# A change to a kernel

A Trainium2 kernel in raw Bass. Each change is traced through the code before it is run; then its result is given, and at the end why.

## The inputs

From the reference program:

~~~python
D_MODEL = 1024
BATCH = 1
SEQ = 256
DEPTH = 2
POOL_WINDOWS = (2, 4, 8, 16)
N_POOL_GROUPS = len(POOL_WINDOWS)
POOL_WIDTH = D_MODEL // 2
POOL_GROUP = POOL_WIDTH // N_POOL_GROUPS
POOL_OUT_GROUP = D_MODEL // N_POOL_GROUPS
ATTN_HEADS = 8
HEAD_DIM = 64
ATTN_WIDTH = ATTN_HEADS * HEAD_DIM
MOBA_BLOCK = 256
MOBA_TOPK = 3
Q_CHUNK = 16
N_BRANCHES = 2
IN_WIDTH = POOL_WIDTH + 3 * ATTN_WIDTH + N_BRANCHES * D_MODEL
PEER_HEADS = 8
PEER_NKEYS = 128
PEER_EXPERTS = PEER_NKEYS * PEER_NKEYS
PEER_QDIM = 256
PEER_HALF = PEER_QDIM // 2
PEER_TOPK = 16
TOKEN_CHUNK = 128
EPS = 1e-6
kernel_name = "hybrid_pool_moba_peer_trunk"
_drawn_inputs = setup_inputs
def setup_inputs(seed: int = 0) -> dict:
    key = jax.random.key(seed)
    ks = jax.random.split(key, 14)
    f = jnp.float32
    nrm = lambda k_, shape, s: jax.random.normal(k_, shape, f) * s
    return {
        "x": nrm(ks[0], (BATCH, SEQ, D_MODEL), 1.0),
        "mix_norm": 1.0 + nrm(ks[1], (DEPTH, D_MODEL), 0.02),
        "w_in": nrm(ks[2], (DEPTH, D_MODEL, IN_WIDTH), D_MODEL ** -0.5),
        "w_pool": nrm(ks[3], (DEPTH, N_POOL_GROUPS, POOL_GROUP, POOL_OUT_GROUP), POOL_GROUP ** -0.5),
        "pool_scale": 1.0 + nrm(ks[4], (DEPTH, D_MODEL), 0.02),
        "w_attn_up": nrm(ks[5], (DEPTH, ATTN_WIDTH, D_MODEL), ATTN_WIDTH ** -0.5),
        "w_out": nrm(ks[6], (DEPTH, D_MODEL, D_MODEL), D_MODEL ** -0.5),
        "ffn_norm": 1.0 + nrm(ks[7], (DEPTH, D_MODEL), 0.02),
        "peer_wq": nrm(ks[8], (DEPTH, D_MODEL, PEER_HEADS * PEER_QDIM), D_MODEL ** -0.5),
        "peer_keys": nrm(ks[9], (DEPTH, 2, PEER_NKEYS, PEER_HALF), PEER_HALF ** -0.5),
        "peer_u": nrm(ks[10], (DEPTH, PEER_EXPERTS, D_MODEL), D_MODEL ** -0.5),
        "peer_v": nrm(ks[11], (DEPTH, PEER_EXPERTS, D_MODEL), PEER_HEADS ** -0.5),
        "final_norm": 1.0 + nrm(ks[12], (D_MODEL,), 0.02),
    }
def setup_inputs(seed=0):
    import zlib
    import numpy as np
    out = dict(_drawn_inputs(seed))
    spreads = {}
    factors = {}
    for name, (base, spread) in spreads.items():
        noise = np.random.default_rng([zlib.crc32(name.encode()), seed]).standard_normal(out[name].shape)
        drawn = base * np.exp(spread * noise) if base else spread * noise
        out[name] = __import__('jax').numpy.asarray(drawn.astype(out[name].dtype))
    for name, factor in factors.items():
        out[name] = (out[name] * factor).astype(out[name].dtype)
    return out
~~~

## The kernel

This version passes the check below. Parts that the changes do not touch are left out, as marked.

~~~python
from contextlib import ExitStack
from math import ceil
import numpy as np
import concourse.bass as bass
from concourse import mybir
F32 = mybir.dt.float32
U32 = mybir.dt.uint32
ALU = mybir.AluOpType
ACT = mybir.ActivationFunctionType
AX = mybir.AxisListType
P = 128
S = 256
NT = S // P
D = 1024
KC = D // P
HEADS, DH = 8, 64
# ... lines 17 to 19 left out
AW = HEADS * DH
NA = AW // P
PH, NK, TOPK = 8, 128, 16
# ... lines 23 to 31 left out
CHUNK_TICKS = (5, 6, 7, 8, 9, 10, 12, 13, 14, 15, 17, 18, 20, 21, 23, 24, 25, 26, 31, 32.5, 34, 35.5,
               42, 45, 48, 51, 54, 57, 60, 63)
EASY = range(29, 46)
CW = 256
CHUNK = KC * CW
UPW = 512
C_Q, C_K, C_V, C_P, C_GATE = 0, 2, 4, 6, 8
C_UP = C_GATE + 8
C_OUT = C_UP + 2
C_PQ = C_OUT + 4
CHUNKS = C_PQ + 8
W_SLOTS = 2
HELD = 12
# ... lines 45 to 50 stand in the diff
TICKS = HK // 2
DIAGS = 3
COLS = 16
NEVER = 1 << 30
DMA_SCRATCH = 2048
OUTS = 4
# ... lines 57 to 73 stand in the diff
        c[:, C_SHORT + g * REACH:C_SHORT + (g + 1) * REACH] = w / np.minimum(np.arange(REACH) + 1, w)
    return c
def weight_chunks(w_in, w_attn_up, w_out, peer_wq):
    depth = w_in.shape[0]
    def cut(w, width):
# ... lines 79 to 81 left out
    return np.concatenate([cut(w_in, CW), cut(w_attn_up, UPW), cut(w_out, CW), cut(peer_wq, CW)], axis=1)
def sides(mix_norm, ffn_norm, peer_keys):
    depth = mix_norm.shape[0]
    gains = np.stack([mix_norm, ffn_norm], axis=1).reshape(depth, 2 * KC, P).transpose(0, 2, 1)
    return np.concatenate([peer_keys.transpose(0, 3, 1, 2).reshape(depth, P, KEYS), gains], axis=2)
def gain_rows(ffn_norm, pool_scale, final_norm):
    depth = ffn_norm.shape[0]
    rows = np.stack([ffn_norm, pool_scale, np.broadcast_to(final_norm, ffn_norm.shape)], axis=1)
    return rows.reshape(depth, G_ROWS, P)
def build(nc, consts, chunks, uv, x, side, rows, w_pool, pool_scale, out):
    depth = side.shape[0]
    windows = depth * NT
    with ExitStack() as ctx:
        def sb(name, shape, dt=F32):
            return ctx.enter_context(nc.sbuf_tensor(name, shape, dt))
        def sem(name):
            return ctx.enter_context(nc.semaphore(name))
        cst = sb("cst", [P, C_END])
        ident = cst[:, C_ID:C_ID + P]
        iota16 = cst[:, C_IOTA:C_IOTA + TOPK]
        xs = sb("xs", [P, NT * D])
        tok = sb("tok", [P, D])
        hT = sb("hT", [P, KC, P])
# ... lines 105 to 111 stand in the diff
        carry = sb("carry", [P, NG * REACH])
        carried = carry[:, :].rearrange("p (g n) -> p g n", n=REACH)
        v_sb = sb("v_sb", [P, NT * AW])
        kT = sb("kT", [P, NA, P])
        mix = sb("mix", [P, NG * (REACH + P)])
# ... lines 117 to 119 left out
        stat = sb("stat", [P, 2, 3])
# ... lines 121 to 136 left out
        buf1 = sb("buf1", [P, 2 * D])
        gates = buf1[:, :]
        pqT = score = buf1[:, :].rearrange("p (a n) -> p a n", a=NHP)
        buf2 = sb("buf2", [P, HEADS * S])
        soft = softT = buf2[:, :].rearrange("p (h n) -> p h n", h=HEADS)
        later_kT = soft[:, HEAD_PAIRS[-1][0]:HEAD_PAIRS[-1][1] + 1:2, :]
        tmp = junk = buf2[:, 0:D]
        rinv_all = buf2[:, 0:P]
# ... lines 145 to 150 stand in the diff
        arg = sb("arg", [P, 2])
        th = sb("th", [P, 2])
        wgt = sb("wgt", [P, COLS])
        diag = sb("diag", [P, DIAGS, P])
        gelu_bias = sb("gelu_bias", [P, 1])
        banks = [ctx.enter_context(nc.psum_tensor(f"bank{i}", [P, BANK], F32)) for i in range(6)]
        ybank = [ctx.enter_context(nc.psum_tensor(f"ybank{i}", [P, BANK], F32)) for i in range(2)]
        row_landed = [sem(f"row_landed{i}") for i in range(RING)]
# ... lines 159 to 164 stand in the diff
        side_in = sem("side_in")
        gains_in = sem("gains_in")
        scale_in = sem("scale_in")
        wpool_in = sem("wpool_in")
        out_in = sem("out_in")
        w_used = sem("w_used")
        bank_full = sem("bank_full")
        a_done, v_done = sem("a_done"), sem("v_done")
        ssq_done = sem("ssq_done")
        rinv_done = sem("rinv_done")
        root_done = sem("root_done")
        rinv_copied = sem("rinv_copied")
# ... lines 177 to 181 left out
        merged_done = sem("merged_done")
# ... lines 183 to 190 left out
        dot_done = sem("dot_done")
# ... lines 192 to 194 left out
        dve_summed = sem("dve_summed")
        pe_summed = sem("pe_summed")
        x_final = sem("x_final")
# ... lines 198 to 203 stand in the diff
            return buf2[:, t * D:(t + 1) * D]
        def blocks(b):
# ... lines 206 to 216 stand in the diff
            return query_tick(w, h) + (2 if w else 1.5)
        def head_tick(w, h, step):
# ... lines 219 to 225 stand in the diff
                return ()
            return (1,) if t in shared else (0, 1)
        def rows_on_vector(t):
# ... lines 229 to 239 left out
        def streamed(mixes, stream_row):
            running = [[mix, -NEVER] for mix in mixes]
            advance(running, -1)
            for t in range(windows * TICKS):
                for r in range(2):
# ... lines 245 to 254 stand in the diff
        def read(w, name):
            done = reads[job[w, name]]
            return done, sum(d is done for d in reads[:job[w, name] + 1])
        def claimed(pe, w, name, reader):
            n = len(reads)
            job[w, name] = n
            reads.append(reader)
            if n >= len(banks):
                done = reads[n - len(banks)]
                pe.wait_ge(done, sum(d is done for d in reads[:n - len(banks) + 1]))
            return banks[n % len(banks)]
        def everywhere(pe, w, row, name):
            for n in range(2):
# ... lines 268 to 272 left out
                ins.then_inc(bank_full, 1)
        def tensor_mix(pe, w):
            tile, layer = w % NT, w // NT
            sources = tile + 1
            def claim(name, reader):
                return claimed(pe, w, name, reader)
# ... lines 279 to 311 stand in the diff
                for m in range(2):
                    if m:
                        yield due(c + 1)
                    wt = weights(c + m)
                    for k in range(KC):
                        ins = pe.matmul(b[:, m * CW:(m + 1) * CW], hT[:, k, :], wt[k][:, :],
                                        start=(k == 0), stop=(k == KC - 1))
                    if m == 0:
                        through(c, ins)
                freed[w, c + 1] = filled(name, ins)
            def cols_by(c, name, n, reader=a_done):
                yield due(c)
                b = claim(name, reader)
                for m in range(n):
                    if m:
                        through(c + m - 1, ins)
                        yield due(c + m)
                    wt = weights(c + m)
                    for half in range(2):
                        lo = half * P
                        for k in range(KC):
                            if c == C_Q and m == half == 0 and k % 4 == 0:
                                pe.wait_ge(*read(w, f"h{k // 4}"))
# ... lines 335 to 340 stand in the diff
                    for k in ks:
                        if r == 0 and k in (4, 6):
                            pe.wait_ge(*read(w, f"g{k // 2 - 1}"))
                        ins = pe.matmul(b[:, 0:P], wt[k][:, r * P:(r + 1) * P], hT[:, k, :],
                                        start=(k == 0), stop=(k == KC - 1))
                    return ins
                def scores(r, b):
                    pe.wait_ge(*read(w, f"pq0{'ab'[r]}"))
                    filled(f"score0{'ab'[r]}", pe.matmul(b[:, 0:NK], pqT[:, r, :], keysT[:, r, :],
                                                         start=True, stop=True))
                filled("pq0a", side(0, claim("pq0a", a_done), range(KC)))
                a_scores, b = claim("score0a", a_done), claim("pq0b", a_done)
                side(1, b, range(4))
# ... lines 354 to 360 stand in the diff
                pe.wait_ge(x_in[w], 16)
            else:
# ... lines 363 to 375 stand in the diff
                for m, hd in enumerate(heads):
                    o, c = (hd % 2) * DH, hd // 2
                    for s in range(sources):
                        its = later_kT[o:o + DH, c // 2, (c % 2) * P:(c % 2 + 1) * P] if s else kT[o:o + DH, c, :]
                        ins = pe.matmul(b[:, m * S + s * P:m * S + (s + 1) * P], qT[o:o + DH, c, :], its,
# ... lines 381 to 385 left out
            if tile == 0 and layer:
                pe.wait_ge(gains_in, 16 * (layer + 1))
# ... lines 388 to 399 left out
            pe.wait_ge(*read(w, "p"))
            pe.wait_ge(wpool_scaled, layer + 1)
            for n in range(2):
                b = claim(f"pool{n}", v_done)
                for j in range(4):
                    g, lo = 2 * n + j // 2, (j % 2) * P
# ... lines 406 to 410 left out
            pe.wait_ge(*read(w, "soft3"))
# ... lines 412 to 420 left out
            for n in range(2):
                yield due(C_UP + n)
                if n == 0:
                    pe.wait_ge(*read(w, "o"))
                wt, b = weights(C_UP + n, UPW), claim(f"up{n}", v_done)
# ... lines 426 to 430 left out
            for n in range(OUTS):
# ... lines 432 to 434 left out
                wt, b = weights(C_OUT + n), claim(f"out{n}", x_mixed)
                for k in range(KC):
                    if n == 0 and k % 4 == 0:
                        pe.wait_ge(merged_done, 2 * w + k // 4 + 1)
# ... lines 439 to 448 left out
            pe.wait_ge(*read(w, "g0"))
            if tile == 0:
                pe.wait_ge(side_in, 16 * (layer + 1))
            if w == 0:
                first_query()
            else:
# ... lines 455 to 461 stand in the diff
                pe.wait_ge(*read(w, f"pq{h}"))
                b = claim(f"score{h}", a_done)
                for r in range(2):
# ... lines 465 to 470 stand in the diff
            everywhere(pe, windows, G_FINAL, "final")
        def tensor_row(pe, t, r):
            w, n = t // TICKS, t % TICKS
            if n == r == 0:
                pe.wait_ge(x_final, 2 * w)
            last = w == windows - 1
            if last and n == TICKS // 2 and r == 0:
                pe.wait_ge(x_mixed, OUTS * windows)
# ... lines 479 to 491 left out
        def scalar_mix(act, w):
            tile, layer = w % NT, w // NT
            width = (tile + 1) * P
            def copy_out(name, dst, view=blocks, func=ACT.Copy, scale=1.0):
                act.activation(dst, view(filled_bank(act, w, name)), func, scale=scale).then_inc(a_done, 1)
            def flat(b):
                return b[:, :]
            def first(n):
                return lambda b: b[:, 0:n * P].rearrange("p (k n) -> p k n", n=P)
# ... lines 501 to 513 stand in the diff
                    act.wait_ge(expert_ready, experts_of(w - 1, 2 * c + 1))
                copy_out(f"gate{c}", gates[:, c * BANK:(c + 1) * BANK], flat, ACT.Tanh, 0.5)
            def exps(n):
                for hd in HEAD_PAIRS[n]:
                    act.wait_ge(smax_done, HEADS * w + HEAD_ORDER.index(hd) + 1)
                    act.activation(soft[:, hd, 0:width], soft[:, hd, 0:width], ACT.Exp, bias=smax[:, hd:hd + 1],
                                   accum_out=ssum[:, hd:hd + 1]).then_inc(exp_done, 1)
            def normalise(lo):
                act.wait_ge(srec_done, w + 1)
                for hd in range(lo, lo + 2):
                    act.activation(soft[:, hd, 0:width], soft[:, hd, 0:width], ACT.Copy,
                                   scale=srec[:, hd:hd + 1]).then_inc(soft_done, 1)
            def soft_out(n):
                copy_out(f"soft{n}", softT[:, 2 * n:2 * n + 2, 0:width],
# ... lines 528 to 550 stand in the diff
            exps(1)
            yield when(w, 15)
            if tile:
                act.wait_ge(carry_made, layer + 1)
                act.activation(reached[:, :, 0:REACH], carried, ACT.Copy)
# ... lines 556 to 558 left out
            act.activation(reached[:, :, REACH:], blocks(filled_bank(act, w, "p")), ACT.Copy).then_inc(p_copied, 1)
# ... lines 560 to 585 left out
            copy_out("o", oT[:, :, :])
            yield when(w, 26)
            gate(3)
            yield when(w, 30)
# ... lines 590 to 596 stand in the diff
            turned(1)
            yield when(w, 40.5)
            turned(2)
            yield when(w, 41)
# ... lines 601 to 607 stand in the diff
                copy_out("pq0a", pqT[:, 0:1, :], first(1))
                root(1)
                copy_out("score0a", score[:, 0:1, :], first(1), scale=stat[:, 1, 2:3])
                copy_out("pq0b", pqT[:, 1:2, :], first(1))
                copy_out("score0b", score[:, 1:2, :], first(1), scale=stat[:, 1, 2:3])
            else:
                root(1)
            for h in range(0 if w else 1, PH):
                yield score_tick(w, h) - (0 if w else 0.5)
                copy_out(f"pq{h}", pqT[:, 2 * h:2 * h + 2, :], first(2))
                yield score_tick(w, h) + (1 if w else 0.5)
# ... lines 619 to 624 stand in the diff
                           accum_out=gsum[:, 0:1]).then_inc(top_exp, 1)
        def scalar_tops(act, w):
            for h in range(0 if w else 1, PH):
# ... lines 628 to 633 left out
        def scalar_row(act, t, r):
            w, n = t // TICKS, t % TICKS
            c = (2 * t + r) % COLS
            if n % (TOPK // 2) == r == 0:
                act.wait_ge(prob_ready, PH * w + n // (TOPK // 2) + 1)
            act.wait_ge(dot_done, 2 * t + r + 1)
# ... lines 640 to 657 left out
            act.activation(diag[:, nth % DIAGS, :], ident, ACT.Copy, scale=wgt[:, c:c + 1]).then_inc(diag_done, 1)
        steps = [0]
        def step(ins):
            ins.then_inc(dve_step, 1)
            steps[0] += 1
# ... lines 663 to 669 stand in the diff
            dve.reciprocal(mean, mean).then_inc(rinv_done, 1)
        def vector_mix(dve, w):
            tile, layer = w % NT, w // NT
            width = (tile + 1) * P
            def bank(name):
                return filled_bank(dve, w, name)
# ... lines 676 to 700 left out
            def maximum():
                dve.tensor_scalar(cmax[:, :], cv[:, 0:1], -1.0, None, ALU.mult).then_inc(cmax_done, 1)
            def sum_search(h, eight):
                cand = score[:, 2 * h:2 * h + 2, :].rearrange("p a k -> p (a k)")
                if eight == 0:
                    all_sums(cand.rearrange("p (i j) -> p i j", i=TOPK), TOPK)
                    if PH * w + h:
                        dve.wait_ge(top_exp, PH * w + h)
# ... lines 709 to 723 left out
            def experts(h, lo, n):
# ... lines 725 to 728 left out
                dve.tensor_scalar(expert[:, h * TOPK + lo:h * TOPK + lo + n], picked[:, 0, these],
                                  float(layer * EXPERTS), None, ALU.add).then_inc(expert_ready, 1)
            def one_hot(h):
                return score[:, 2 * h:2 * h + 2, :].rearrange("p a (k i) -> p (a k) i", i=TOPK)
            def first_experts():
                for r in range(2):
                    dve.wait_ge(*read(w, f"score0{'ab'[r]}"))
# ... lines 736 to 744 left out
            def weigh_heads(h):
                mine = prob[:, h * TOPK:(h + 1) * TOPK]
                dve.wait_ge(top_exp, PH * w + h + 1)
# ... lines 748 to 771 stand in the diff
                b = bank(f"qk{n}")
                for m, hd in enumerate(heads):
                    slope = 2.0 ** (-8.0 * (hd + 1) / HEADS)
                    ins = dve.scalar_tensor_tensor(
                        out=soft[:, hd, 0:width], in0=cst[:, C_SHORT - width:C_SHORT],
                        scalar=slope, in1=b[:, m * S:m * S + width], op0=ALU.mult, op1=ALU.add)
                ins.then_inc(v_done, 1)
                dve.wait_ge(*read(w, f"qk{n}"))
# ... lines 780 to 795 left out
            if tile == 0:
                for g, wide in enumerate(WINDOWS):
                    lo = REACH - wide + 1
# ... lines 799 to 802 left out
            for g, wide in enumerate(WINDOWS):
                lo = REACH - wide + 1
                ins = dve.scalar_tensor_tensor(out=mT[:, g, :], in0=reached[:, g, lo:lo + P], scalar=1.0 / wide,
                                               in1=b[:, g * P:(g + 1) * P], op0=ALU.mult, op1=ALU.subtract)
            ins.then_inc(v_done, 1)
            if tile == 0:
                yield when(w, 18)
                dve.wait_ge(wpool_in, 16 * (layer + 1))
# ... lines 811 to 831 left out
            for n in range(2):
# ... lines 833 to 836 left out
                dve.scalar_tensor_tensor(out=tmp[:, cols], in0=gates[:, D + n * BANK:D + (n + 1) * BANK], scalar=1.0,
                                         in1=bank(f"up{n}")[:, :], op0=ALU.add, op1=ALU.mult).then_inc(v_done, 1)
                settle(dve)
                dve.wait_ge(*read(w, f"up{n}"))
                dve.tensor_tensor(merged[:, cols], merged[:, cols], tmp[:, cols], ALU.add).then_inc(merged_done, 1)
            for n in range(OUTS):
                yield when(w, 33 + 1.5 * n)
                part = x_of(tile)[:, n * CW:(n + 1) * CW]
                dve.scalar_tensor_tensor(out=part, in0=bank(f"out{n}")[:, 0:CW], scalar=0.5, in1=part,
                                         op0=ALU.mult, op1=ALU.add).then_inc(x_mixed, 1)
            yield when(w, 42)
            if w == 0:
                dve.wait_ge(x_mixed, OUTS)
                dve.scalar_tensor_tensor(out=tmp, in0=x_of(tile), scalar=1.0, in1=x_of(tile), op0=ALU.mult,
                                         op1=ALU.mult, accum_out=stat[:, 1, 0:1]).then_inc(ssq_done, 1)
# ... lines 852 to 864 left out
            for h in range(0 if w else 1, PH):
                yield head_tick(w, h, 0) - 0.5
                dve.wait_ge(*read(w, f"score{h}"))
# ... lines 868 to 877 left out
                pick_side(1, 0, TOPK, one_hot(h))
                experts(h, 0, TOPK)
                weigh_heads(h)
# ... lines 881 to 888 stand in the diff
                                         in1=filled_bank(dve, w, f"gain{n}")[:, :], op0=ALU.mult,
                                         op1=ALU.mult).then_inc(v_done, 1)
            dve.wait_ge(*read(w, "gain1"))
        def dot(dve, g):
            at = g % COLS
            dve.wait_ge(row_landed[g % RING], 16 * (g // RING + 1))
            dve.scalar_tensor_tensor(out=ring[:, g % RING, 0:D], in0=ring[:, g % RING, 0:D], scalar=1.0,
                                     in1=tok[:, :], op0=ALU.mult, op1=ALU.mult,
                                     accum_out=dots[:, at:at + 1]).then_inc(dot_done, 1)
        def weighted(dve, t, r):
# ... lines 899 to 905 left out
            dve.scalar_tensor_tensor(out=total, in0=ring[:, (2 * t + r) % RING, D:2 * D], scalar=wgt[:, c:c + 1],
                                     in1=total, op0=ALU.mult, op1=ALU.add).then_inc(dve_summed, 1)
        def close(dve, w):
            dve.wait_ge(dve_summed, vector_rows(TICKS * (w + 1)))
            dve.wait_ge(pe_summed, tensor_rows(TICKS * (w + 1)))
            for m in range(2):
                part = x_of(w % NT)[:, m * BANK:(m + 1) * BANK]
                dve.tensor_tensor(part, part, ybank[m][:, :], ALU.add).then_inc(x_final, 1)
        def close_last(dve):
            t = windows * TICKS - 1
            dve.wait_ge(pe_summed, tensor_rows(t))
            for r in range(2):
# ... lines 918 to 921 left out
                for m in range(2):
                    part = x_of((windows - 1) % NT)[:, m * BANK:(m + 1) * BANK]
                    ins = dve.scalar_tensor_tensor(
# ... lines 925 to 927 left out
                    if r:
                        ins.then_inc(x_final, 1)
# ... lines 930 to 941 left out
        def final_scalar(act, tile):
# ... lines 943 to 953 left out
            act.activation(normed(tile)[:, 0:BANK], normed(tile)[:, 0:BANK], ACT.Copy,
                           scale=stat[:, tile, 2:3]).then_inc(normed_a, 1)
        def final_vector(dve, tile):
# ... lines 957 to 964 left out
            dve.wait_ge(root_done, 2 * windows + tile + 1)
            dve.wait_ge(gained, 2 * tile + 2)
            dve.tensor_scalar(normed(tile)[:, BANK:D], normed(tile)[:, BANK:D], stat[:, tile, 2:3], None,
                              ALU.mult).then_inc(normed_v, 1)
# ... lines 969 to 971 left out
        with nc.Block(no_gpsimd_drain=True) as block:
# ... lines 973 to 977 left out
            def _(act):
                act.dma_start(cst[:, 0:C_DIST], consts[:, 0:C_DIST]).then_inc(ident_in, 16)
                act.dma_start(beside[:, :], side[0]).then_inc(side_in, 16)
                act.dma_start(gains[:, :], rows[0]).then_inc(gains_in, 16)
# ... lines 982 to 997 left out
            def _(pool):
                for g in range(windows * HK):
                    w, at = g // HK, g % HK
                    if g == 0:
                        pool.wait_ge(expert_ready, 1)
                    elif g == 8:
# ... lines 1004 to 1009 stand in the diff
                            pool.wait_ge(pe_summed, tensor_rows(t) + rows_on_tensor(t).index(r) + 1)
                        else:
                            pool.wait_ge(dve_summed, vector_rows(t) + rows_on_vector(t).index(r) + 1)
# ... lines 1013 to 1015 left out
                    ).then_inc(row_landed[g % RING], 16)
            @block.sync
            def _(sp):
                def chunk(w, c):
                    if c in HELD_CHUNKS:
                        if w % NT:
                            return
                        if w:
# ... lines 1024 to 1038 stand in the diff
                    sp.wait_ge(bank_full, job[NT * layer - 1, f"score{PH - 1}"] + 1)
# ... lines 1040 to 1065 stand in the diff
                        sp.wait_ge(done, t + 1)
                        sp.dma_start(out[0, t * P:(t + 1) * P, cols], normed(t)[:, cols]).then_inc(out_in, 16)
                sp.wait_ge(out_in, 16 * 2 * NT)
def kernel(**inputs):
    import concourse.bacc as bacc
# ... lines 1071 to 1084 stand in the diff
    for name, v in laid.items():
        v = np.ascontiguousarray(v)
        arrays[f"in_{name}"] = v
# ... lines 1088 to 1092 left out
~~~

## The check

Each version is built for the chip and then run in the instruction-level simulator with its race detector on. The run must end, and the outputs must be finite and agree with the reference within bounds. A version can fail by a data race, a semaphore race, a deadlock, NaN or inf, wrong values, a read of memory that it has not written, or a refusal by the build. The simulator fills memory that was never written with NaN and refuses most reads of bytes that still belong to an earlier tile.

## Change 1, to the kernel above

~~~diff
--- before.py
+++ after.py
@@ -45,6 +45,7 @@
 HELD_CHUNKS = range(C_UP, C_UP + HELD)
 SLOT_CHUNKS = [c for c in range(CHUNKS) if c not in HELD_CHUNKS]
 EARLY = C_UP
+NEXT_CHUNKS = (C_K, C_K + 1, C_V, C_V + 1)
 HEAD_PAIRS = [(hd, hd + 2) for hd in range(HEADS) if hd % 4 < 2]
 HEAD_ORDER = [hd for heads in HEAD_PAIRS for hd in heads]
 RING = 7
@@ -57,17 +58,19 @@
 REACH = max(WINDOWS)
 C_ID = 0
 C_IOTA = C_ID + P
-C_DIST = C_IOTA + TOPK
+C_GAIN = C_IOTA + TOPK
+C_DIST = C_GAIN + 2 * KC
 C_SHORT = C_DIST + S
 C_END = C_SHORT + NG * REACH
 G_FFN, G_POOL, G_FINAL = 0, KC, 2 * KC
 G_ROWS = 3 * KC
 KEYS = 2 * NK
 SIDE = KEYS + 2 * KC
-def constants():
+def constants(gains):
     c = np.zeros((P, C_END), np.float32)
+    c[:, C_GAIN:C_DIST] = gains
     c[:, C_ID:C_ID + P] = np.eye(P, dtype=np.float32)
-    c[:, C_IOTA:C_IOTA + TOPK] = np.arange(TOPK)
+    c[:, C_IOTA:C_GAIN] = np.arange(TOPK)
     q, k = np.arange(P)[:, None] + (NT - 1) * P, np.arange(S)[None, :]
     c[:, C_DIST:C_SHORT] = np.where(k <= q, k - q, MASKED)
     for g, w in enumerate(WINDOWS):
@@ -105,7 +108,8 @@
         gains = sb("gains", [G_ROWS, P])
         beside = sb("beside", [P, SIDE])
         keysT = beside[:, 0:KEYS].rearrange("p (a n) -> p a n", a=2)
-        gainT = beside[:, KEYS:].rearrange("p (n k) -> p n k", n=2)
+        first_gainT = cst[:, C_GAIN:C_DIST].rearrange("p (n k) -> p n k", n=2)
+        later_gainT = beside[:, KEYS:].rearrange("p (n k) -> p n k", n=2)
         wpool = sb("wpool", [P, NG, GOUT])
         held = sb("held", [P, HELD, CHUNK])
         wring = sb("wring", [P, W_SLOTS, CHUNK])
@@ -145,6 +149,8 @@
         merged = buf2[:, D:2 * D]
         mergedT = merged.rearrange("p (k n) -> p k n", n=P)
         ring = sb("ring", [P, RING, 2 * D])
+        next_hT_made = ring[:, 0, D:2 * D].rearrange("p (k n) -> p k n", n=P)
+        next_hT = buf1[:, D:2 * D].rearrange("p (k n) -> p k n", n=P)
         dots = sb("dots", [P, COLS])
         half_p = sb("half_p", [P, COLS])
         sq = sb("sq", [P, 2])
@@ -159,6 +165,8 @@
         held_landed = [sem(f"held_landed{i}") for i in range(HELD)]
         w_landed = [sem(f"w_landed{i}") for i in range(W_SLOTS)]
         early_landed = [sem(f"early_landed{i}") for i in range(1, RING)]
+        gain_spread = sem("gain_spread")
+        next_moved = sem("next_moved")
         x_in = [sem(f"x_in{t}") for t in range(NT)]
         ident_in = sem("ident_in")
         tables_in = sem("tables_in")
@@ -198,6 +206,8 @@
         gained = sem("gained")
         normed_a, normed_v = sem("normed_a"), sem("normed_v")
         bias_set = sem("bias_set")
+        def gain_of(layer):
+            return later_gainT if layer else first_gainT
         def x_of(tile):
             return xs[:, tile * D:(tile + 1) * D]
         def normed(t):
@@ -206,11 +216,18 @@
             return b[:, :].rearrange("p (k n) -> p k n", n=P)
         def when(w, tick):
             return TICKS * (w - 1) + MIX_START + tick
-        first_heads = [(-10, -8, -0.5), (1, 2, 3), (4, 5, 6), (8, 9, 10), (12, 13, 15), (17, 18, 20), (21, 23, 24),
+        first_heads = [(-10, -8, -0.5), (1, 2, 3), (6, 7, 8), (9, 10, 11), (12, 13, 15), (17, 18, 20), (21, 23, 24),
                        (26, 27, 29)]
         later_heads = (46.5, 52, 57, 63, 68.5, 74, 79, 84)
         last_heads = (46.5, 52, 63, 70, 77, 84, 91, 98)
-        first_queries = (-19, -17, -15, 0, 1.5, 3, 4.5, 6)
+        first_queries = (-19, -17, 2, 3.5, 5, 6.5, 8, 9.5)
+        second_queries = (9, 10)
+        def chunk_tick(w, c):
+            if w == 1 and c < C_K:
+                return when(w, second_queries[c])
+            return when(w, CHUNK_TICKS[c])
+        def after_queries(w, tick):
+            return when(w, tick + 4 if w == 1 else tick)
         def query_tick(w, h):
             return when(w, CHUNK_TICKS[C_PQ + h]) if w else first_queries[h]
         def score_tick(w, h):
@@ -219,7 +236,9 @@
             if w == 0:
                 return first_heads[h][step]
             return when(w, (last_heads if w == windows - 1 else later_heads)[h] + 2 * step)
-        shared = {when(w, ceil(n)) for w in range(1, windows) for n in (*CHUNK_TICKS, *EASY)} | {ceil(n) for n in first_queries}
+        shared = {ceil(chunk_tick(w, c)) for w in range(1, windows) for c in range(CHUNKS)
+                  if w > 1 or c not in NEXT_CHUNKS}
+        shared |= {when(w, n) for w in range(1, windows) for n in EASY} | {ceil(n) for n in first_queries}
         shared |= {TICKS * w for w in range(1, windows)}
         def rows_on_tensor(t):
             if t == windows * TICKS - 1:
@@ -245,10 +264,17 @@
                     stream_row(t, r)
                     advance(running, t - (1 - r) / 2)
         job, reads, freed = {}, [], {}
-        def slot_turn(w, c):
-            return w * len(SLOT_CHUNKS) + SLOT_CHUNKS.index(c) - EARLY
         def early(w, c):
-            return w == 0 and c < EARLY
+            return w == 0 and c < EARLY or w == 1 and c in NEXT_CHUNKS
+        slot_order = [(w, c) for w in range(windows) for c in SLOT_CHUNKS if not early(w, c)]
+        slot_turns = {use: n for n, use in enumerate(slot_order)}
+        def early_place(w, c):
+            if w == 0:
+                return c % (RING - 1), c // (RING - 1)
+            i = RING - 1 - len(NEXT_CHUNKS) + NEXT_CHUNKS.index(c)
+            return i, len(range(i, EARLY, RING - 1))
+        def norm_turn(m):
+            return {1: 2, 2: 1}.get(m, m)
         def filled_bank(engine, w, name):
             engine.wait_ge(bank_full, job[w, name] + 1)
             return banks[job[w, name] % len(banks)]
@@ -279,33 +305,33 @@
             def filled(name, ins):
                 ins.then_inc(bank_full, 1)
                 return bank_full, job[w, name] + 1
-            def turn(name, reader, lo, n):
+            def turn(name, reader, lo, n, of=tile):
                 b = claim(name, reader)
                 for j in range(n):
-                    ins = pe.transpose(b[:, j * P:(j + 1) * P], x_of(tile)[:, (lo + j) * P:(lo + j + 1) * P], ident)
+                    ins = pe.transpose(b[:, j * P:(j + 1) * P], x_of(of)[:, (lo + j) * P:(lo + j + 1) * P], ident)
                 filled(name, ins)
             def turn_mixed(n):
                 lo, blocks_ = ((0, 4), (4, 2), (6, 2))[n]
                 pe.wait_ge(x_mixed, OUTS * w + (lo + blocks_) // 2)
                 turn(f"g{n}", a_done, lo, blocks_)
-            def weights(c, width=CW):
+            def weights(c, width=CW, w=w):
                 def split(rows):
                     return [rows[:, lo:lo + width] for lo in range(0, rows.shape[1], width)]
                 if c in HELD_CHUNKS:
                     pe.wait_ge(held_landed[c - C_UP], 16 * (layer + 1))
                     return split(held[:, c - C_UP, :])
                 if early(w, c):
-                    turn, i = divmod(c, RING - 1)
-                    pe.wait_ge(early_landed[i], 16 * (turn + 1))
+                    i, before = early_place(w, c)
+                    pe.wait_ge(early_landed[i], 16 * (before + 1))
                     return split(ring[:, i + 1, :])
-                n = slot_turn(w, c)
+                n = slot_turns[w, c]
                 pe.wait_ge(w_landed[n % W_SLOTS], 16 * (n // W_SLOTS + 1))
                 return split(wring[:, n % W_SLOTS, :])
-            def through(c, ins):
+            def through(c, ins, w=w):
                 ins.then_inc(w_used, 1)
                 freed[w, c] = (w_used, sum(s is w_used for s, _ in freed.values()) + 1)
             def due(c):
-                return query_tick(w, c - C_PQ) if c >= C_PQ else when(w, CHUNK_TICKS[c])
+                return query_tick(w, c - C_PQ) if c >= C_PQ else chunk_tick(w, c)
             def rows_by(c, name, reader):
                 yield due(c)
                 b = claim(name, reader)
@@ -335,6 +361,29 @@
                             ins = pe.matmul(b[:, m * CW + lo:m * CW + lo + P], wt[k][:, lo:lo + P], hT[:, k, :],
                                             start=(k == 0), stop=(k == KC - 1))
                 freed[w, c + n - 1] = filled(name, ins)
+            def next_keys_values():
+                pe.wait_ge(next_moved, 1)
+                b = claimed(pe, 1, "k", a_done)
+                for m in range(2):
+                    wt = weights(C_K + m, w=1)
+                    for lo in range(0, CW, P):
+                        for k in range(KC):
+                            ins = pe.matmul(b[:, m * CW + lo:m * CW + lo + P], wt[k][:, lo:lo + P], next_hT[:, k, :],
+                                            start=(k == 0), stop=(k == KC - 1))
+                    if m == 0:
+                        through(C_K, ins, w=1)
+                ins.then_inc(bank_full, 1)
+                freed[1, C_K + 1] = bank_full, job[1, "k"] + 1
+                b = claimed(pe, 1, "v", a_done)
+                for m in range(2):
+                    wt = weights(C_V + m, w=1)
+                    for k in range(KC):
+                        ins = pe.matmul(b[:, m * CW:(m + 1) * CW], next_hT[:, k, :], wt[k][:, :],
+                                        start=(k == 0), stop=(k == KC - 1))
+                    if m == 0:
+                        through(C_V, ins, w=1)
+                ins.then_inc(bank_full, 1)
+                freed[1, C_V + 1] = bank_full, job[1, "v"] + 1
             def first_query():
                 wt = weights(C_PQ)
                 def side(r, b, ks):
@@ -354,7 +403,7 @@
                 scores(0, a_scores)
                 freed[w, C_PQ] = filled("pq0b", side(1, b, range(4, KC)))
                 scores(1, claim("score0b", a_done))
-            yield when(w, 3)
+            yield after_queries(w, 3)
             if w == 0:
                 pe.wait_ge(ident_in, 16)
             if w < NT:
@@ -363,13 +412,22 @@
                 pe.wait_ge(x_final, 2 * (w - NT + 1))
             turn("h0", v_done, 0, 4)
             turn("h1", v_done, 4, 4)
-            pe.wait_ge(root_done, 2 * w + 1)
-            b = claim("rinv", rinv_copied)
-            filled("rinv", pe.matmul(b[:, 0:P], stat[:, 0, 2:3].to_broadcast([P, P]), ident, start=True, stop=True))
+            def spread_rinv(name, m):
+                pe.wait_ge(root_done, norm_turn(m) + 1)
+                b = claim(name, rinv_copied)
+                filled(name, pe.matmul(b[:, 0:P], stat[:, 0, 2:3].to_broadcast([P, P]), ident, start=True, stop=True))
+            spread_rinv("rinv", 2 * w)
+            if w == 0:
+                pe.wait_ge(x_in[1], 16)
+                turn("next0", v_done, 0, 4, of=1)
+                turn("next1", v_done, 4, 4, of=1)
             yield from cols_by(C_Q, "q", 2)
-            yield from cols_by(C_K, "k", 2)
-            yield from rows_by(C_V, "v", a_done)
-            yield when(w, 11)
+            if w == 0:
+                spread_rinv("next_rinv", 2)
+            if w != 1:
+                yield from cols_by(C_K, "k", 2)
+                yield from rows_by(C_V, "v", a_done)
+            yield when(w, 11.5 if w == 1 else 11)
             pe.wait_ge(*read(w, "k"))
             for n, heads in enumerate(HEAD_PAIRS):
                 b = claim(f"qk{n}", v_done)
@@ -455,7 +513,7 @@
                 pe.wait_ge(*read(w, "g2"))
             for h in range(0 if w else 1, PH):
                 yield from cols_by(C_PQ + h, f"pq{h}", 1)
-                if h == (PH - 3 if w else 1):
+                if w and h == PH - 3:
                     pe.wait_ge(gains_in, 16 * (layer + 1))
                     everywhere(pe, w, G_FFN, "gain")
                 yield score_tick(w, h)
@@ -465,6 +523,8 @@
                     ins = pe.matmul(b[:, r * NK:(r + 1) * NK], pqT[:, 2 * h + r, :], keysT[:, r, :],
                                     start=True, stop=True)
                 filled(f"score{h}", ins)
+                if w == 0 and h == 1:
+                    next_keys_values()
         def tensor_final(pe):
             yield TICKS * (windows - 1) + 46
             pe.wait_ge(gains_in, 16 * depth)
@@ -501,13 +561,19 @@
             def squares(n):
                 act.activation(junk, x_of(tile), ACT.Square, accum_out=stat[:, n, 0:1]).then_inc(ssq_done, 1)
             def root(n):
-                act.wait_ge(rinv_done, 2 * w + n + 1)
+                act.wait_ge(rinv_done, norm_turn(2 * w + n) + 1)
                 act.activation(stat[:, n, 2:3], stat[:, n, 1:2], ACT.Sqrt).then_inc(root_done, 1)
-                act.wait_ge(root_done, 2 * w + n + 1)
+                act.wait_ge(root_done, norm_turn(2 * w + n) + 1)
+            def next_norm():
+                act.wait_ge(x_in[1], 16)
+                act.activation(gates[:, 0:D], x_of(1), ACT.Square, accum_out=stat[:, 0, 0:1]).then_inc(ssq_done, 1)
+                act.wait_ge(bank_full, job[0, "rinv"] + 1)
+                act.wait_ge(rinv_done, norm_turn(2) + 1)
+                act.activation(stat[:, 0, 2:3], stat[:, 0, 1:2], ACT.Sqrt).then_inc(root_done, 1)
             def turned(n):
                 b = filled_bank(act, w, f"g{n}")
                 for j, k in enumerate((range(4), range(4, 6), range(6, 8))[n]):
-                    ins = act.activation(hT[:, k, :], b[:, j * P:(j + 1) * P], ACT.Copy, scale=gainT[:, 1, k:k + 1])
+                    ins = act.activation(hT[:, k, :], b[:, j * P:(j + 1) * P], ACT.Copy, scale=gain_of(layer)[:, 1, k:k + 1])
                 ins.then_inc(a_done, 1)
             def gate(c):
                 if w:
@@ -528,23 +594,33 @@
                          lambda b: b[:, :].rearrange("p (h n) -> p h n", n=S)[:, :, 0:width])
             if w == 0:
                 act.activation(warm[:, 0:1], gelu_bias[:, :], ACT.Sqrt)
-            yield when(w, 1)
-            if w < NT:
-                act.wait_ge(x_in[w], 16)
-            else:
-                act.wait_ge(x_final, 2 * (w - NT + 1))
-            squares(0)
-            yield when(w, 2)
-            root(0)
-            yield when(w, 8)
+            def keys(w):
+                if w % NT == 0:
+                    act.activation(kT[:, :, :], blocks(filled_bank(act, w, "k")), ACT.Copy).then_inc(a_done, 1)
+                else:
+                    act.activation(later_kT, filled_bank(act, w, "k")[:, :].rearrange("p (a n) -> p a n", n=S),
+                                   ACT.Copy).then_inc(a_done, 1)
+            def values(w):
+                mine = v_sb[:, w % NT * AW:(w % NT + 1) * AW]
+                act.activation(mine, filled_bank(act, w, "v")[:, :], ACT.Copy).then_inc(a_done, 1)
+            if w != 1:
+                yield when(w, 1)
+                if w == 0:
+                    act.wait_ge(x_in[0], 16)
+                else:
+                    act.wait_ge(x_final, 2 * (w - NT + 1))
+                squares(0)
+                yield when(w, 2)
+                root(0)
+                if w == 0:
+                    next_norm()
+            yield when(w, 11 if w == 1 else 8)
             copy_out("q", qT[:, :, :], scale=DH ** -0.5)
-            yield when(w, 10)
-            if tile == 0:
-                copy_out("k", kT[:, :, :])
-            else:
-                copy_out("k", later_kT, lambda b: b[:, :].rearrange("p (a n) -> p a n", n=S))
-            yield when(w, 12)
-            copy_out("v", v_sb[:, tile * AW:(tile + 1) * AW], flat)
+            if w != 1:
+                yield when(w, 10)
+                keys(w)
+                yield when(w, 12)
+                values(w)
             yield when(w, 14)
             exps(0)
             yield when(w, 14.5)
@@ -590,7 +666,12 @@
             if w == 0:
                 act.activation(warm[:, 1:2], gelu_bias[:, :], ACT.Sqrt)
             yield when(w, 38)
-            if tile == 0:
+            if w == 0:
+                act.wait_ge(ident_in, 16)
+                act.wait_ge(merged_done, 2)
+                act.wait_ge(*read(w, "next1"))
+                act.activation(next_hT, next_hT_made, ACT.Copy).then_inc(next_moved, 1)
+            elif tile == 0:
                 act.wait_ge(side_in, 16 * (layer + 1))
             turned(0)
             yield when(w, 39)
@@ -601,7 +682,10 @@
             if w:
                 act.wait_ge(x_mixed, OUTS * (w + 1))
                 act.wait_ge(merged_done, 2 * (w + 1))
-                act.wait_ge(*read(w - 1, "gain1"))
+                if w == 1:
+                    act.wait_ge(dot_done, 1)
+                else:
+                    act.wait_ge(*read(w - 1, "gain1"))
                 squares(1)
             yield when(w, 43)
             if w == 0:
@@ -619,6 +703,9 @@
                 copy_out(f"score{h}", score[:, 2 * h:2 * h + 2, :], first(2), scale=stat[:, 1, 2:3])
                 if w == 0 and h == 1:
                     top(act, 0, 0)
+                    keys(1)
+                    yield 1
+                    values(1)
         def top(act, w, h):
             act.wait_ge(cmax_done, PH * w + h + 1)
             act.activation(prob[:, h * TOPK:(h + 1) * TOPK], cv[:, :], ACT.Exp, bias=cmax[:, 0:1],
@@ -663,7 +750,7 @@
         def settle(dve):
             dve.wait_ge(dve_step, steps[0])
         def inverse_mean(dve, m):
-            dve.wait_ge(ssq_done, m + 1)
+            dve.wait_ge(ssq_done, norm_turn(m) + 1)
             mean = stat[:, m % 2, 1:2]
             step(dve.tensor_scalar(mean, stat[:, m % 2, 0:1], 1.0 / D, EPS, ALU.mult, ALU.add))
             settle(dve)
@@ -748,24 +835,35 @@
                 step(dve.reciprocal(gsum[:, :], gsum[:, :]))
                 settle(dve)
                 dve.tensor_scalar(mine, mine, gsum[:, 0:1], 0.5, ALU.mult, ALU.mult).then_inc(prob_ready, 1)
-            yield when(w, 2)
-            inverse_mean(dve, 2 * w)
-            yield when(w, 4.5)
-            if tile == 0:
-                dve.wait_ge(side_in, 16 * (layer + 1))
-            dve.tensor_copy(rinv_all[:, :], bank("rinv")[:, 0:P]).then_inc(rinv_copied, 1)
-            dve.wait_ge(*read(w, "rinv"))
-            for half in range(2):
-                if half:
-                    yield when(w, 5)
-                b = bank(f"h{half}")
+            def copy_rinv(name):
+                dve.tensor_copy(rinv_all[:, :], bank(name)[:, 0:P]).then_inc(rinv_copied, 1)
+                dve.wait_ge(*read(w, name))
+            def norm_half(dst, name, half):
+                b = bank(f"{name}{half}")
                 for j in range(4):
                     k = 4 * half + j
-                    ins = dve.scalar_tensor_tensor(out=hT[:, k, :], in0=b[:, j * P:(j + 1) * P],
-                                                   scalar=gainT[:, 0, k:k + 1], in1=rinv_all[:, :],
+                    ins = dve.scalar_tensor_tensor(out=dst[:, k, :], in0=b[:, j * P:(j + 1) * P],
+                                                   scalar=gain_of(layer)[:, 0, k:k + 1], in1=rinv_all[:, :],
                                                    op0=ALU.mult, op1=ALU.mult)
                 ins.then_inc(v_done, 1)
-            if w == 0:
+            if w != 1:
+                yield when(w, 2)
+                inverse_mean(dve, 2 * w)
+            yield after_queries(w, 4.5)
+            if w == 0:
+                dve.wait_ge(ident_in, 16)
+            elif tile == 0:
+                dve.wait_ge(side_in, 16 * (layer + 1))
+            copy_rinv("rinv")
+            norm_half(hT, "h", 0)
+            yield after_queries(w, 5)
+            norm_half(hT, "h", 1)
+            if w == 0:
+                inverse_mean(dve, 2)
+                copy_rinv("next_rinv")
+                norm_half(next_hT_made, "next", 0)
+                norm_half(next_hT_made, "next", 1)
+                dve.wait_ge(*read(w, "next1"))
                 dve.wait_ge(tables_in, 16)
             for n, heads in enumerate(HEAD_PAIRS):
                 yield when(w, 13 + n / 2)
@@ -881,8 +979,14 @@
         def hand_over(dve, w):
             if w:
                 dve.wait_ge(dot_done, HK * w)
-            dve.wait_ge(root_done, 2 * w + 2)
+            dve.wait_ge(root_done, norm_turn(2 * w + 1) + 1)
             dve.wait_ge(x_mixed, OUTS * (w + 1))
+            if w == 0:
+                dve.wait_ge(gain_spread, 16)
+                step(dve.scalar_tensor_tensor(out=tok[:, :], in0=x_of(0), scalar=stat[:, 1, 2:3], in1=tok[:, :],
+                                              op0=ALU.mult, op1=ALU.mult))
+                settle(dve)
+                return
             for n in range(2):
                 cols = slice(n * BANK, (n + 1) * BANK)
                 dve.scalar_tensor_tensor(out=tok[:, cols], in0=x_of(w % NT)[:, cols], scalar=stat[:, 1, 2:3],
@@ -1004,6 +1108,10 @@
                         pool.wait_ge(expert_ready, 2)
                     elif at % TOPK == 0:
                         pool.wait_ge(expert_ready, experts_of(w, at // TOPK))
+                    if g == 0:
+                        pool.wait_ge(next_moved, 1)
+                    if RING - len(NEXT_CHUNKS) <= g < RING:
+                        pool.wait_ge(*freed[1, NEXT_CHUNKS[g - RING]])
                     if g >= RING:
                         t, r = divmod(g - RING, 2)
                         if r in rows_on_tensor(t):
@@ -1024,15 +1132,14 @@
                             sp.wait_ge(*freed[w - 1, c])
                         dst, landed = held[:, c - C_UP, :], held_landed[c - C_UP]
                     elif early(w, c):
-                        i = c % (RING - 1)
-                        if c >= RING - 1:
-                            sp.wait_ge(*freed[w, c - RING + 1])
+                        i, before = early_place(w, c)
+                        if before:
+                            sp.wait_ge(*freed[0, i + (before - 1) * (RING - 1)])
                         dst, landed = ring[:, i + 1, :], early_landed[i]
                     else:
-                        n = slot_turn(w, c)
+                        n = slot_turns[w, c]
                         if n >= W_SLOTS:
-                            was_in, was = divmod(n - W_SLOTS + EARLY, len(SLOT_CHUNKS))
-                            sp.wait_ge(*freed[was_in, SLOT_CHUNKS[was]])
+                            sp.wait_ge(*freed[slot_order[n - W_SLOTS]])
                         dst, landed = wring[:, n % W_SLOTS, :], w_landed[n % W_SLOTS]
                     sp.dma_start(dst, chunks[w // NT, c, :, :]).then_inc(landed, 16)
                 def heads(layer):
@@ -1040,26 +1147,30 @@
                     sp.dma_start(beside[:, :], side[layer]).then_inc(side_in, 16)
                     sp.wait_ge(bank_full, job[NT * layer - 1, "gain1"] + 1)
                     sp.dma_start(gains[:, :], rows[layer]).then_inc(gains_in, 16)
-                sp.dma_start(x_of(0), x[0, 0:P, :]).then_inc(x_in[0], 16)
+                for t in range(NT):
+                    sp.dma_start(x_of(t), x[0, t * P:(t + 1) * P, :]).then_inc(x_in[t], 16)
                 for w in range(windows):
                     tile, layer = w % NT, w // NT
                     for c in range(CHUNKS):
                         if tile == 0 and layer and c == 0:
                             heads(layer)
-                        chunk(w, c)
+                        if w != 1 or c not in NEXT_CHUNKS:
+                            chunk(w, c)
                         if w == 0 and c == C_V:
                             sp.dma_start(cst[:, C_DIST:], consts[:, C_DIST:]).then_inc(tables_in, 16)
                         if tile == 0 and c == C_P:
                             if layer:
                                 sp.wait_ge(bank_full, job[w - 1, "pool1"] + 1)
                                 sp.wait_ge(*read(w - 1, "pool1"))
-                            sp.dma_start(wpool[:, :, :], w_pool[layer].rearrange("g c o -> c g o")
-                                         ).then_inc(wpool_in, 16)
+                            sp.dma_start(wpool[:, :, :], w_pool[layer]).then_inc(wpool_in, 16)
                             if layer == 0:
                                 sp.dma_start(ring[:, 0, 0:D], pool_scale[0:1, :].to_broadcast([P, D])
                                              ).then_inc(scale_in, 16)
-                        if w == 0 and c == C_PQ:
-                            sp.dma_start(x_of(1), x[0, P:, :]).then_inc(x_in[1], 16)
+                    if w == 0:
+                        for c in NEXT_CHUNKS:
+                            chunk(1, c)
+                        spread = rows[0:1, G_FFN:G_FFN + KC, :].rearrange("o k n -> o (k n)").to_broadcast([P, D])
+                        sp.dma_start(tok[:, :], spread).then_inc(gain_spread, 16)
                 for t in range(NT):
                     for n, done in enumerate((normed_a, normed_v)):
                         cols = slice(n * BANK, (n + 1) * BANK)
@@ -1071,14 +1182,15 @@
     from concourse.bass_utils import run_bass_kernel_spmd
     nc = bacc.Bacc("TRN2", target_bir_lowering=False, num_devices=1, dynamic_dma_scratch_size=DMA_SCRATCH)
     a = {n: np.asarray(v) for n, v in inputs.items()}
+    side = sides(a["mix_norm"], a["ffn_norm"], a["peer_keys"])
     laid = {
-        "consts": constants(),
+        "consts": constants(side[0, :, KEYS:]),
         "chunks": weight_chunks(a["w_in"], a["w_attn_up"], a["w_out"], a["peer_wq"]),
         "uv": np.concatenate([a["peer_u"], a["peer_v"]], axis=2).reshape(-1, 2 * D),
         "x": a["x"],
-        "side": sides(a["mix_norm"], a["ffn_norm"], a["peer_keys"]),
+        "side": side,
         "rows": gain_rows(a["ffn_norm"], a["pool_scale"], a["final_norm"]),
-        "w_pool": a["w_pool"],
+        "w_pool": a["w_pool"].transpose(0, 2, 1, 3),
         "pool_scale": a["pool_scale"],
     }
     arrays, args = {}, []
~~~

### Trace

1. Hunks in order:
- `NEXT_CHUNKS = (2,3,4,5)`; `C_GAIN` columns in `cst`; `first_gainT` / `later_gainT`.
- `next_hT_made` in `ring[:,0,D:2D]`, `next_hT` in `buf1[:,D:2D]`; semaphores `gain_spread`, `next_moved`.
- Ticks: `first_queries`, `second_queries`, `chunk_tick`, `after_queries`, `shared`. Slots: `early`, `slot_turns`, `early_place`. Norm counts: `norm_turn`.
- TensorE: `next0`, `next1`, `next_rinv`; `next_keys_values` claims `(1,"k")` and `(1,"v")` inside window 0; window 1 skips its own k and v; w=0 `gain` banks dropped.
- ScalarE: `next_norm`, `keys`, `values`, the `next_hT` copy, q at 11 for w=1.
- VectorE: `norm_half`, and a w=0 `hand_over` that uses a pre-spread `tok`.
- Pool and SP: waits for ring slots 0 and 3..6, chunk order, spread DMA, host layouts.

2. Norm counters. Does `norm_turn` {1:2, 2:1} match the increments? `ssq_done`: `squares(0)` gives 1, `next_norm` gives 2, VectorE's w=0 square gives 3. `inverse_mean(2)` waits for 1+1=2, and m=1 would wait for 3. `rinv_done` and `root_done` follow the same order, and m=3 gives 4. `stat[:,0,2:3]` is rewritten only after `act.wait_ge(bank_full, job[0, "rinv"] + 1)`, so TensorE has read the first value. Counts agree.

3. First claims in window 0: h0=0, h1=1, rinv=2, next0=3, next1=4, q=5, next_rinv=6, k=7, v=8, qk0=9. Claim 6 waits for h0's read; claim 9 waits for `v_done` 3, which is next0. VectorE reads next0 after next_rinv, which needs `root_done` 2, and that needs ScalarE's square and VectorE's `inverse_mean(2)`. Could it be a cycle? `next_norm` precedes the q copy on ScalarE and `x_in[1]` is loaded at the start, so every link moves forward.

4. Gains and the temporary hT. `first_gainT` lies in `cst[:,0:C_DIST]`, and both readers wait for `ident_in`. `next_hT_made` sits in the upper half of ring slot 0; early chunks take slots 1..6 and `pool_scale` the lower half. Gather g=0 waits for `next_moved`. The copy into `buf1[:,D:2D]` overwrites gates 2 and 3 after `merged_done` 2, when VectorE has consumed both. Those columns are also pqT heads 4..7; pq4 is filled on TensorE after `next_keys_values`, and the Trainium skill's TensorE page says matmuls complete in program order, so ScalarE's write of pq4 comes later.

5. Early slots for w=1: i=2,3,4,5 with `before` = 3,3,2,2. SP waits for `freed[0, 14]`, 15, 10 and 11, the last users of slots 3..6. TensorE waits for 64, 64, 48, 48 on `early_landed`. Pool for g=3..6 indexes `NEXT_CHUNKS[-4..-1]`, in matching order. No overlap here.

6. `later_kT` is soft heads 5 and 7, columns 1280..1535 and 1792..2047 of `buf2`, inside `merged`. Window 0's out projection is finished by then: ScalarE's `turned` read banks that TensorE filled after waiting for `x_mixed`. `tmp` and `rinv_all` lie below column 1024. `values(1)` writes a part of `v_sb` that is fresh.

7. hT reuse in w=1: TensorE refills h0 at `after_queries(w, 3)`, 4 ticks later than before, while the last first query moves from 6 to 9.5, 3.5 later. The old margin is kept or widened.

8. Now the waits that belonged to the moved k. Window 1 on TensorE issues `yield from cols_by(C_Q, "q", 2)`, skips k and v, then `pe.wait_ge(*read(w, "k"))` and the qk matmuls, whose stationary operand is `qT[o:o + DH, c, :]`. Which wait makes qT ready? In w=0 the claims are q, then k, both with reader `a_done`; k's count includes q's copy. In w=1 `job[1,"k"]` is claimed in window 0 after score1, while q is claimed at `when(1,9)`. `read` sums `a_done` only over `reads[:job+1]`, so k's count excludes q's copy. That wait passes long before ScalarE has run `copy_out("q", qT[:, :, :], ...)` for window 1.

9. Might the claim of qk0 cover it? It waits for `reads[n - 6]`; q is n-1 when nothing is claimed between. Window 0's queries are due by 9.5 and score7 comes at 9.5+1.5=11. Even with a few other claims between, q would have to be six back. The qk loop's own lines show nothing between `b = claim(...)` and the head loop. The claims of qk1..qk3 reach back at most to n-3 relative to qk0, before q.

10. Might a streamed row cover it through `diag_done`? The rows run as (t,0), advance to t-0.5, (t,1), advance to t. The body of `advance` is left out; the `shared` rule uses `ceil(n)`, which fits a step due at n running at the advance that reaches n. Write M for `MIX_START`. ScalarE's q copy is due at M+11, after its row (M+11,1). TensorE's qk is due at M+11.5, after row (M+12,0). That row would help only if it were on TensorE. `chunk_tick(1, C_P)` is `when(1,12)`, C_P is not in `NEXT_CHUNKS`, so M+12 is in `shared` and `rows_on_tensor` gives (1,). Row (M+12,0) belongs to VectorE. TensorE's last row is (M+11,1), whose diag ScalarE issued before the q copy. The rows close nothing.

11. Effect. TensorE fills q's bank, and ScalarE must wait for that `bank_full` before writing qT. TensorE meanwhile is free to read qT with no semaphore from that copy. The Trainium skill's architecture page says engines run in parallel and synchronize only through semaphores. So ScalarE's write of qT and TensorE's read in qk0 of window 1 are unordered; the read can also take window 0's queries.

12. Remaining places. w=0 `hand_over` waits for `gain_spread`, and `settle` follows it. The w=1 `squares(1)` wait on `dot_done` 1 replaces the missing w=0 gain1. `w_pool` is transposed on the host to match `c g o`, and `heads` uses w=1's gain1, which still exists. The `a_done` order pq1, score1, k, v, pq2 matches ScalarE's keys, values, pq2.

13. Forecast: the printed lines leave no ordering edge from window 1's q copy to its qk matmuls. The race detector should report qT before any output is compared. Stale queries would also give wrong values, but later. The remaining doubt lies in left-out row and `advance` code that might add an edge.

Verdict before the run: it fails with a data race (chance of passing: 8 in 100).

### Result

The version failed with a data race.

~~~text
RaceCondition: Single-core race (core 0)
READ(mix) without proper synchronization with prior op WRITE(mix) which is Activation instruction #247, but this READ is only synchronized with Activation instructions through #246.
Prior Instruction I-4199 : ACT Activation wait:S[bank_full]>=58 out=[dt.float32@mix_set:[[576, 128], [1, 512]]] in=[dt.float32@bank3_set:[[512, 128], [1, 512]], 0, 0.125, 0] func=ActivationFunctionType.Copy  update:S[a_done]++1
Current Instruction I-840 :  PE Matmult wait:S[a_done]>=34 out=[dt.float32@bank4_set:[[512, 128], [1, 128]]] in=[dt.float32@kT_set:[[512, 64], [1, 128]], dt.float32@mix_set:[[576, 64], [1, 128]]] start_tensor_calc=True stop_tensor_calc=True tile_size=(64, 128) tile_position=(0, 0) 
~~~

## Trying a fix

Steps 8 to 10 already found this fault. Activation #247 is window 1's q copy, writing `qT` in `mix` with scale 0.125; PE Matmult I-840 is its qk reader. Its `a_done` 34 is k's count, taken in window 0. TensorE needs q's own count there too.

~~~diff
--- before.py
+++ after.py
@@ -429,4 +429,5 @@
                 yield from rows_by(C_V, "v", a_done)
             yield when(w, 11.5 if w == 1 else 11)
+            pe.wait_ge(*read(w, "q"))
             pe.wait_ge(*read(w, "k"))
             for n, heads in enumerate(HEAD_PAIRS):
~~~

In window 1 the new wait counts the q copy, so every qk matmul follows the write of `qT`; elsewhere k's larger count already includes it. No cycle is likely: TensorE fills q's bank at ticks 9 and 10, ScalarE copies it at 11, and TensorE waits at 11.5. The count needs ScalarE to copy score7 of window 0 before q, as claimed. A fault in the moved buffers that this race hid remains possible. Chance of passing: 85 in 100.

The patched version passed the check.

The pass confirms that q's count on `a_done` closes the race; the patched version was not run on a chip. The patch cures the fault and gives up no part of the change; in window 1 the kept k wait, and elsewhere the new q wait, adds nothing. "Its `a_done` 34 is k's count" is false: the named claims give k 22, and 34 is likely pq7's, job 52, awaited by `qk0`'s claim. The pass shows no fault in the moved buffers.

## Why change 1 failed

The rule, from `read`, which sums increments only up to the named job: a wait on such a count does not order a read behind a producer that its engine runs after the last increment counted, so such a producer needs its own or a later count or another chain of waits. Before the change each window claimed q and then k, both read through `a_done`, so k's count covered q's copy too. A chip would be harmed: the Trainium skill's architecture page says engines run in parallel and synchronize only through semaphores, so the matmul can read old bytes of `mix`.

The trace in hindsight. Step 8 decided it, and step 9 closed the bank claims. Step 10 leaned on the left-out body of `advance`, and the message's "through #246" agrees with it; that settles the doubt kept in step 13 about an unseen ordering edge.

Step 11's "window 0's queries" rests on left-out lines: the message puts qT inside `mix`, so which old bytes would be read is not shown, and the race report came before any wrong value. No second fault was named, and the patched version's pass showed none.

To carry over. When a job that shares a counting semaphore is claimed earlier than before, check each consumer that waited on that job's count for other operands whose producers the old count included and the new one does not, here q, which had been claimed before k.
